# A change to a kernel

A Trainium2 kernel in raw Bass for eight cores. Each change is traced through the code before it is run; then its result is given, and at the end why.

## The inputs

From the reference program:

~~~python
D_MODEL = 2048
BATCH = 8
SEQ = 2048
DEPTH = 1
DEC_BATCH = 8
DEC_SEQ = 64
PAST_LEN = 1024
CHUNK = 64
Q_BLOCK = 128
FOX_HEADS = 12
FOX_HEAD_DIM = 128
FOX_WIDTH = FOX_HEADS * FOX_HEAD_DIM
CONV_WIDTH = 1536
CONV_K = 3
MEM_TOKENS = 256
MEM_HEADS = 4
MEM_HEAD_DIM = 256
MEM_WIDTH = MEM_HEADS * MEM_HEAD_DIM
N_BRANCH = 3
LN_EPS = 1e-5
NEG_INF = -1e30
DN_ALPHA = (2 * DEPTH) ** 0.25
DN_BETA = (8 * DEPTH) ** -0.25
IN_SIZES = (FOX_WIDTH, FOX_WIDTH, FOX_WIDTH, FOX_HEADS, FOX_WIDTH,
            CONV_WIDTH, CONV_WIDTH, CONV_WIDTH, CONV_WIDTH, MEM_WIDTH, MEM_WIDTH)
IN_WIDTH = 4 * FOX_WIDTH + FOX_HEADS + 4 * CONV_WIDTH + 2 * MEM_WIDTH
kernel_name = "fox_shortconv_memxattn_gated_hybrid_step"
def setup_inputs(seed: int = 0) -> dict:
    key = jax.random.key(seed)
    ks = jax.random.split(key, 24)
    f32 = jnp.float32
    L = DEPTH
    def nrm(k, shape, scale):
        return jax.random.normal(k, shape, f32) * scale
    return {
        "x_prompt": nrm(ks[0], (BATCH, SEQ, D_MODEL), 1.0),
        "x_sample": nrm(ks[1], (DEC_BATCH, DEC_SEQ, D_MODEL), 1.0),
        "mem_prompt": nrm(ks[2], (BATCH, MEM_TOKENS, D_MODEL), 1.0),
        "cache_fox_k": nrm(ks[3], (L, DEC_BATCH, PAST_LEN, FOX_HEADS, FOX_HEAD_DIM), 1.0),
        "cache_fox_v": nrm(ks[4], (L, DEC_BATCH, PAST_LEN, FOX_HEADS, FOX_HEAD_DIM), 1.0),
        "cache_fox_logf": jax.nn.log_sigmoid(nrm(ks[5], (L, DEC_BATCH, PAST_LEN, FOX_HEADS), 1.0) + 3.0),
        "state_conv": nrm(ks[6], (L, DEC_BATCH, CONV_K - 1, CONV_WIDTH), 1.0),
        "cache_mem_k": nrm(ks[7], (L, DEC_BATCH, MEM_TOKENS, MEM_HEADS, MEM_HEAD_DIM), 1.0),
        "cache_mem_v": nrm(ks[8], (L, DEC_BATCH, MEM_TOKENS, MEM_HEADS, MEM_HEAD_DIM), 1.0),
        "w_in": nrm(ks[9], (L, D_MODEL, IN_WIDTH), D_MODEL ** -0.5),
        "fox_bf": jnp.linspace(1.0, 4.0, FOX_HEADS)[None, :] + nrm(ks[10], (L, FOX_HEADS), 0.1),
        "conv_w": nrm(ks[11], (L, CONV_K, CONV_WIDTH), CONV_K ** -0.5),
        "conv_b": nrm(ks[12], (L, CONV_WIDTH), 0.01),
        "w_mem_kv": nrm(ks[13], (L, D_MODEL, 2 * MEM_WIDTH), D_MODEL ** -0.5),
        "w_fox_out": nrm(ks[14], (L, FOX_WIDTH, D_MODEL), FOX_WIDTH ** -0.5 * DN_BETA),
        "w_conv_out": nrm(ks[15], (L, CONV_WIDTH, D_MODEL), CONV_WIDTH ** -0.5 * DN_BETA),
        "w_mem_out": nrm(ks[16], (L, MEM_WIDTH, D_MODEL), MEM_WIDTH ** -0.5 * DN_BETA),
        "w_merge": nrm(ks[17], (L, D_MODEL, N_BRANCH * D_MODEL), D_MODEL ** -0.5),
        "b_merge": nrm(ks[18], (L, N_BRANCH * D_MODEL), 0.01),
        "w_o": nrm(ks[19], (L, D_MODEL, D_MODEL), D_MODEL ** -0.5 * DN_BETA),
        "ln_g": 1.0 + nrm(ks[20], (L, D_MODEL), 0.01),
        "ln_b": nrm(ks[21], (L, D_MODEL), 0.01),
    }
~~~

## The kernel

This version passes the check below. Parts that the changes do not touch are left out, as marked.

~~~python
import collections
import heapq
import numpy as np
import ml_dtypes
import concourse.bass as bass
import concourse.mybir as mybir
from concourse.bass_utils import run_bass_kernel_spmd
F32 = mybir.dt.float32
BF16 = mybir.dt.bfloat16
ALU = mybir.AluOpType
AF = mybir.ActivationFunctionType
PE, ACT, DVE, POOL, SP = "pe", "act", "dve", "pool", "sp"
ENGS = [PE, ACT, DVE, POOL, SP]
class Res:
    __slots__ = ("name", "w", "r")
    def __init__(self, name=""):
        self.name = name
        self.w = None
        self.r = {}
# ... lines 20 to 34 left out
class Sched:
# ... lines 36 to 57 left out
    def add(self, eng, fn, reads=(), writes=(), dmasem=None):
        op = Op(eng, fn)
        op.dmasem = dmasem
        for r in reads:
            self._dep(op, r.w)
        for w in writes:
            self._dep(op, w.w)
            for rr in w.r.values():
                self._dep(op, rr)
        if dmasem is not None:
            dmasem.count += 16
        key = dmasem if dmasem is not None else eng
        for r in reads:
            r.r[key] = op
        for w in writes:
            w.w = op
            w.r = {}
        self.ops[eng].append(op)
        return op
    def emit(self, block, es):
# ... lines 78 to 84 left out
        esem = {e: es.enter_context(nc.semaphore("prog_" + e)) for e in [PE, ACT, DVE, POOL]}
        for d in self.dmasems:
            d.sem = es.enter_context(nc.semaphore("dma_" + d.name))
# ... lines 88 to 100 left out
                        engobj.wait_ge(key, v)
                        waited[key] = v
                ins = op.fn(engobj)
                if op.dmasem is not None:
                    ins.then_inc(op.dmasem.sem, 16)
                elif op.marked:
                    ins.then_inc(esem[e], 1)
            if e == SP:
                for d in self.dmasems:
                    if d.count > 0:
                        engobj.wait_ge(d.sem, d.count)
        @block.tensor
        def _(eng):
            run(PE, eng)
        @block.scalar
        def _(eng):
            run(ACT, eng)
        @block.vector
        def _(eng):
            run(DVE, eng)
        @block.gpsimd
        def _(eng):
            run(POOL, eng)
        @block.sync
        def _(eng):
# ... lines 126 to 131 stand in the diff
    return lambda e: e.matmul(out, lhsT=in_, rhs=ident, start=True, stop=True)
def DMA(out, in_, **kw):
    return lambda e: e.dma_start(out=out, in_=in_, **kw)
def ACTF(out, in_, func, bias=None, scale=None):
    kw = {}
    if bias is not None:
        kw["bias"] = bias
    if scale is not None:
        kw["scale"] = scale
    return lambda e: e.activation(out=out, in_=in_, func=func, **kw)
def COPY(out, in_):
    def f(e):
        if hasattr(e, "activation"):
            return e.activation(out=out, in_=in_, func=AF.Copy)
        return e.tensor_copy(out=out, in_=in_)
    return f
def TT(out, in0, in1, op):
    return lambda e: e.tensor_tensor(out=out, in0=in0, in1=in1, op=op)
def TS(out, in0, s1, op0, s2=None, op1=None):
    if op1 is None:
        return lambda e: e.tensor_scalar(out=out, in0=in0, scalar1=s1, scalar2=None, op0=op0)
    return lambda e: e.tensor_scalar(out=out, in0=in0, scalar1=s1, scalar2=s2, op0=op0, op1=op1)
def STT(out, in0, scalar, in1, op0, op1):
    return lambda e: e.scalar_tensor_tensor(out=out, in0=in0, scalar=scalar, in1=in1, op0=op0, op1=op1)
D = 2048
NP = 2048
NS = 64
NT = NP + NS
# ... lines 160 to 168 left out
NB = 352
TB = [(NB * i, NB) for i in range(6)]
LB = 5
# ... lines 172 to 188 left out
IN_SPECS = [
    ("xp", [NP, D], F32), ("xs", [NS, D], F32),
    *[(f"xT{i}", [128, 16, NB], F32) for i in range(6)],
# ... lines 192 to 198 left out
    ("identb", [128, 128], BF16), ("identf", [128, 128], F32), ("onesb", [128, 128], BF16),
# ... lines 200 to 202 left out
class Sb:
# ... lines 204 to 207 left out
    def at(self, off, name, shape, dt, res):
# ... lines 209 to 214 left out
        for (o, e, rl) in self.live:
            if o < off + nb and off < e:
                for r0 in rl:
# ... lines 218 to 220 left out
                    for rr in r0.r.values():
                        inh[("r", k)] = rr
# ... lines 223 to 231 left out
    def tile(self, name, shape, dt, res):
        nb = int(np.prod(shape[1:])) * mybir.dt.size(dt)
        nb = (nb + 63) // 64 * 64
        assert self.top + nb <= self.hi, f"region overflow at {name}: {self.top + nb} > {self.hi}"
        t = self.sb.at(self.top, name, shape, dt, res)
        self.top += nb
        return t
# ... lines 239 to 251 left out
        self.S = S
# ... lines 253 to 256 left out
    def pe(self, fn, ncols, reads, writes):
        self.S.add(PE, fn, reads=reads, writes=writes)
        c = max(ncols, 96) / 2.4 + 3.0
        self.tick(c)
        return c
# ... lines 262 to 276 left out
class Filler:
    def __init__(self):
        self.q = collections.deque()
        self.credit = 0.0
    def add(self, *gens):
        self.q.extend(gens)
# ... lines 283 to 302 left out
def build():
    nc = bass.Bass("TRN2", target_bir_lowering=False)
    I = {n: nc.dram_tensor(n, s, dt, kind="ExternalInput").ap() for (n, s, dt) in IN_SPECS}
    O = {n: nc.dram_tensor(n, s, F32, kind="ExternalOutput").ap() for (n, s) in OUT_SPECS}
# ... lines 307 to 316 left out
    SB = Sb(nc)
    S = Sched(nc)
    E = Em(S)
    bank = nc.alloc_psum_tensor("bank", [128, 8, 512], F32)
    banks = [bank[:, i, :] for i in range(8)]
    bankr = [Res(f"bank{i}") for i in range(8)]
    BK = list(zip(banks, bankr))
    C0 = Region(SB, SB_LO, SB_LO + 6144)
    r_const = Res("const")
    r_c2 = Res("const2")
    identb = C0.tile("identb", [128, 128], BF16, [r_const])
    identf = C0.tile("identf", [128, 128], F32, [r_const])
    onesb = C0.tile("onesb", [128, 128], BF16, [r_const])
    masknegb = C0.tile("masknegb", [128, 128], BF16, [r_const])
    nbf = C0.tile("nbf", [H, 1], F32, [r_const])
    ones1 = C0.tile("ones1", [128, 1], F32, [r_const])
    epsb = C0.tile("epsb", [128, 1], F32, [r_const])
    bm = C0.tile("bm", [128, 48], F32, [r_c2])
    cwT = C0.tile("cwT", [128, 3, 12], F32, [r_c2])
    cbT = C0.tile("cbT", [128, 12], F32, [r_c2])
    sconvT = C0.tile("sconvT", [128, 12, 2], F32, [r_c2])
# ... lines 338 to 348 left out
    r_xT = [[Res(f"xT{b}_{i}") for i in range(4)] for b in range(6)]
    d_xT = [[S.dmasem(f"xT{b}_{i}") for i in range(4)] for b in range(6)]
    xall = SB.at(XT0, "xT", [128, 6, 16, NB], BF16, [r for rs in r_xT for r in rs])
    xT = [xall[:, b, :, :] for b in range(6)]
# ... lines 353 to 391 left out
    def load_next(si):
# ... lines 393 to 398 left out
        dst = t[:, 0:nk, :] if nk else t[:].rearrange("p a b -> p (a b)")
        S.add(POOL, DMA(dst, src), writes=[r], dmasem=d)
# ... lines 401 to 407 left out
    def proj(key, tb, drain, free=False, rq=None):
        t0, n = TB[tb]
        w, rw = W(key)
        bk, rb = PJ.next()
        for k in range(16):
            yield E.pe(MM(bk[:, 0:n], w[:, k, :], xT[tb][:, k, 0:n], k == 0, k == 15), n,
                       [rw, r_xT[tb][k // 4]] + ([rq[k // 4]] if rq else []), [rb])
# ... lines 415 to 454 left out
    def silu(bk, rb, n, dst, rd, exp):
        if not exp:
            S.add(ACT, ACTF(dst, bk[:, 0:n], AF.Silu), reads=[rb], writes=[rd])
# ... lines 458 to 460 left out
        S.add(ACT, ACTF(e[:, 0:n], bk[:, 0:n], AF.Exp, scale=-1.0), reads=[rb], writes=[re])
        S.add(ACT, COPY(g[:, 0:n], bk[:, 0:n]), reads=[rb], writes=[rg])
        def s1():
            S.add(DVE, TS(e[:, 0:n], e[:, 0:n], EMAX, ALU.min, 1.0, ALU.add), reads=[re], writes=[re])
            E.later(0.9, s2)
        def s2():
            S.add(ACT, ACTF(e[:, 0:n], e[:, 0:n], AF.Ln), reads=[re], writes=[re])
            S.add(ACT, ACTF(e[:, 0:n], e[:, 0:n], AF.Exp, scale=-1.0), reads=[re], writes=[re])
            E.later(1.3, s3)
        def s3():
            S.add(DVE, TT(dst, g[:, 0:n], e[:, 0:n], ALU.mult), reads=[rg, re], writes=[rd])
        E.later(0.9, s1)
    def g_k(h, tb, raw=False):
        i = h % 2
        def drain(bk, rb, t0, n):
            t, r = kv32.next()
            S.add(ACT, COPY(t[:, 0:n], bk[:, 0:n]), reads=[rb], writes=[r])
            def f():
                S.add(SP, DMA(O["kT_o"][h, :, t0:t0 + n], t[:, 0:n]), reads=[r], dmasem=d_kv[id(r)])
                S.add(POOL, COPY(kT[i][:, t0:t0 + n], t[:, 0:n]), reads=[r], writes=[r_k[i][tb]])
            E.later(0.7, f)
        return drain if raw else proj(("K", h), tb, drain, tb == LB)
    def g_v(h, tb, raw=False):
        def drain(bk, rb, t0, n):
            t, r = kv32.next()
            S.add(ACT, COPY(t[:, 0:n], bk[:, 0:n]), reads=[rb], writes=[r])
            def f():
                S.add(SP, DMA(O["vT_o"][h, :, t0:t0 + n], t[:, 0:n]), reads=[r], dmasem=d_kv[id(r)])
                S.add(POOL, COPY(vT[:, t0:t0 + n], t[:, 0:n]), reads=[r], writes=[r_vT[tb]])
            E.later(0.7, f)
        return drain if raw else proj(("V", h), tb, drain, tb == LB)
    def g_q(h, tb, raw=False):
        i = h % 2
        def drain(bk, rb, t0, n):
            S.add(ACT, COPY(qT[i][:, t0:t0 + n], bk[:, 0:n]), reads=[rb], writes=[r_q[i][tb]])
# ... lines 496 to 502 left out
    def vtrans(h, g):
        i = h % 2
        ch = range(g * 4, min(g * 4 + 4, 17))
        bk, rb = PJ.next()
        for j, c in enumerate(ch):
            t0, tn = TCH[c]
            yield E.pe(TRM(bk[0:tn, j * 128:(j + 1) * 128], vT[:, t0:t0 + tn], identb[:, :]), 128,
                       [r_vT[b] for b in blks(t0, tn)] + [r_const], [rb])
        if g < 4:
            S.add(ACT, COPY(vb[i][:, g * 4:g * 4 + 4, :], bk[:, :].rearrange("p (a b) -> p a b", b=128)),
                  reads=[rb], writes=[r_v[i][g]])
        else:
            S.add(ACT, COPY(vb[i][0:NS, 16, :], bk[0:NS, 0:128]), reads=[rb], writes=[r_v[i][g]])
# ... lines 516 to 535 left out
    def load_x(b):
        for q in range(4):
            S.add(POOL, DMA(xT[b][:, 4 * q:4 * q + 4, :], I[f"xT{b}"][:, 4 * q:4 * q + 4, :]),
                  writes=[r_xT[b][q]], dmasem=d_xT[b][q])
    r_k0 = [Res(f"k0_{q}") for q in range(4)]
    d_k0 = [S.dmasem(f"k0_{q}") for q in range(4)]
    for q in range(4):
        S.add(POOL, DMA(xT[0][:, 4 * q:4 * q + 4, :], I["xT0"][:, 4 * q:4 * q + 4, :]), writes=[r_xT[0][q]], dmasem=d_xT[0][q])
# ... lines 544 to 556 left out
    for t, n in ((identb, "identb"), (identf, "identf"), (onesb, "onesb"), (masknegb, "masknegb"), (nbf, "fox_bf")):
        S.add(SP, DMA(t[:], I[n]), writes=[r_const], dmasem=dconst)
    S.add(SP, DMA(lcT[:, 0:PAST], I["clfT"]), writes=[r_lc], dmasem=d_lc)
    for t, n in ((bm, "b_merge"), (cwT, "conv_w"), (cbT, "conv_b"), (sconvT, "sconv")):
        S.add(SP, DMA(t[:], I[n]), writes=[r_c2], dmasem=dc2)
    S.add(DVE, lambda e: e.memset(ones1[:], 1.0), writes=[r_const])
    S.add(DVE, lambda e: e.memset(epsb[:], LN_EPS), writes=[r_const])
    S.add(DVE, TS(nbf[:], nbf[:], -1.0, ALU.mult), reads=[r_const], writes=[r_const])
    def SCAN(out, data1, n, init):
        return lambda e: e.tensor_tensor_scan(out=out, data0=ones1[0:H, 0:1].broadcast_to([H, n]), data1=data1,
                                               initial=init, op0=ALU.mult, op1=ALU.add)
    S.add(DVE, SCAN(cumS[:, 0:PAST], lcT[:, 0:PAST], PAST, 0.0), reads=[r_lc, r_const], writes=[r_cus])
# ... lines 569 to 571 left out
    def pro_block(tb, gens):
        t0, n = TB[tb]
        bs = [PPJ.next() for _ in gens]
        for q in range(4):
            for (key, drain), (bk, rb) in zip(gens, bs):
                for k in range(4 * q, 4 * q + 4):
                    if key is None:
                        E.pe(MM(bk[0:H, 0:n], wf[:, k, :], xT[tb][:, k, 0:n], k == 0, k == 15), n, [r_wf, r_xT[tb][q]], [rb])
                    else:
                        w, rw = W(key)
                        E.pe(MM(bk[:, 0:n], w[:, k, :], xT[tb][:, k, 0:n], k == 0, k == 15), n, [rw, r_xT[tb][q]], [rb])
# ... lines 583 to 588 left out
    def drain_f(tb, bk, rb, t0, n):
        t, r = et.next()
        S.add(ACT, ACTF(t[0:H, 0:n], bk[0:H, 0:n], AF.Exp, bias=nbf[:, 0:1], scale=-1.0), reads=[rb, r_const], writes=[r])
        S.add(ACT, ACTF(t[0:H, 0:n], t[0:H, 0:n], AF.Ln, bias=1.0), reads=[r], writes=[r])
# ... lines 593 to 595 left out
        S.add(DVE, SCAN(cumP[:, t0:t0 + np_], logfT[:, t0:t0 + np_], np_, init), reads=[r_lf[tb], r_const, r_cum], writes=[r_cum])
        S.add(SP, DMA(O["lf_o"][:, t0:t0 + n], logfT[:, t0:t0 + n]), reads=[r_lf[tb]], dmasem=d_lf)
        S.add(SP, DMA(cum_scr[:, t0:t0 + np_], cumP[:, t0:t0 + np_]), reads=[r_cum], writes=[r_cscr[tb]], dmasem=d_cs[tb])
        if tb == LB:
            S.add(DVE, SCAN(cumS[:, PAST:PAST + NS], logfT[:, NP:NT], NS, cumS[:, PAST - 1:PAST]),
                  reads=[r_lf[LB], r_const, r_cus], writes=[r_cus])
            S.add(SP, DMA(cum_scr[:, NP:NP + NS], cumS[:, PAST:PAST + NS]), reads=[r_cus], writes=[r_cscr[6]], dmasem=d_cs[6])
    def ncc_group(part):
        bk, rb = PJ.next()
        if part == 0:
            for c in range(8):
                E.pe(TR(bk[:, c * H:(c + 1) * H], cumP[:, c * 128:(c + 1) * 128], identf[0:H, 0:H]), 96, [r_cum, r_const], [rb])
# ... lines 608 to 610 left out
        for c in range(8, 16):
            E.pe(TR(bk[:, c * H:(c + 1) * H], cumP[:, c * 128:(c + 1) * 128], identf[0:H, 0:H]), 96, [r_cum, r_const], [rb])
        for c in range(9):
            n = 128 if c < 8 else NS
            E.pe(TR(bk[0:n, (16 + c) * H:(17 + c) * H], cumS[:, c * 128:c * 128 + n], identf[0:H, 0:H]), 96, [r_cus, r_const], [rb])
# ... lines 616 to 621 left out
    def load_cqb(h, qb):
# ... lines 623 to 633 left out
        def fmask():
            m, rm = cqd.next()
            e[2], e[3] = m, rm
            if qb == 4:
                S.add(POOL, TT(m[0:NS, 0:NS], t[0:NS, :], masknegb[0:NS, 0:NS], ALU.add), reads=[r, r_const], writes=[rm])
            else:
                S.add(POOL, TT(m[:, :].rearrange("p (c q) -> p c q", q=128), t[:, :].rearrange("p (c q) -> p c q", q=128),
                               masknegb[:, :].unsqueeze(1).broadcast_to([128, 4, 128]), ALU.add),
                      reads=[r, r_const], writes=[rm])
# ... lines 643 to 646 left out
    mq_ = collections.deque()
# ... lines 648 to 656 left out
    def qb_end(h, qb, ob, ro, ac, rac, t_on):
        t0, n = QB[qb]
        (hi, rhi), (lo, rlo) = hl.next(), hl.next()
        def f1():
            S.add(POOL, COPY(hi[:, 0:n], ac[:, 0:n]), reads=[rac], writes=[rhi])
            S.add(POOL, TT(lo[:, 0:n], ac[:, 0:n], hi[:, 0:n], ALU.subtract), reads=[rac, rhi], writes=[rlo])
            E.later(2.8, f2)
        def f2():
            bk, rb = PJ.next()
            E.pe(MM(bk[:, 0:n], onesb[:, :], hi[:, 0:n], True, False), n, [rhi, r_const], [rb])
            E.pe(MM(bk[:, 0:n], onesb[:, :], lo[:, 0:n], False, True), n, [rlo, r_const], [rb])
            l, rrl = rl.next()
            S.add(ACT, ACTF(l[:, 0:n], bk[:, 0:n], AF.Ln), reads=[rb], writes=[rrl])
            S.add(ACT, ACTF(l[:, 0:n], l[:, 0:n], AF.Exp, scale=-1.0), reads=[rrl], writes=[rrl])
            E.later(1.6, lambda: f3(l, rrl))
        def f3(l, rrl):
            o, r = on.next()
            S.add(DVE, TT(o[:, 0:n], ob[:, 0:n], l[:, 0:n], ALU.mult), reads=[ro, rrl], writes=[r])
            E.later(0.7, lambda: f4(o, r))
        def f4(o, r):
            a, ra = aob.next()
            for b in blks(t0, n):
                c0, cn = TB[b]
                lo_, hi_ = max(c0, t0), min(c0 + cn, t0 + n)
                S.add(POOL, TT(a[:, lo_ - t0:hi_ - t0], o[:, lo_ - t0:hi_ - t0], sg[b][:, lo_ - c0:hi_ - c0], ALU.mult),
                      reads=[r, r_sg[b]], writes=[ra])
            def f5():
                for p in range(t0 // 704, (t0 + n - 1) // 704 + 1):
                    lo_, hi_ = max(704 * p, t0), min(704 * p + 704, t0 + n)
                    S.add(SP, DMA(a_scr[0][p][:, h, lo_ - 704 * p:hi_ - 704 * p], a[:, lo_ - t0:hi_ - t0]), reads=[ra],
                          writes=[r_as[0][p]], dmasem=d_ao[id(ra)])
# ... lines 688 to 710 left out
    def step(s):
# ... lines 712 to 721 left out
        ob, ro = q.o
# ... lines 723 to 727 left out
        if kc == "A":
            kcT, rk, _, vc, rv, _ = cache[i]
            y, ry = rl.next()
            def pre():
                S.add(DVE, TT(y[:, :].rearrange("p (c q) -> p c q", q=NS),
                              cq[:, 0:NS].unsqueeze(1).broadcast_to([128, 8, NS]),
                              ncc[:, 16:24, h].unsqueeze(2).broadcast_to([128, 8, NS]), ALU.add),
                      reads=[rcq, r_ncc2], writes=[ry])
            pre()
            for c in range(8):
                E.pe(MM(sb[:, c * NS:(c + 1) * NS], kcT[:, c * 128:(c + 1) * 128], qT[i][:, t0:t0 + NS], True, True), NS,
                     [rk] + rq, [rs])
            S.add(DVE, STT(x[:, :], sb[:, :], SCALE, y[:, :], ALU.mult, ALU.add), reads=[rs, ry], writes=[rx])
            E.later(T_EXP, lambda: S.add(ACT, ACTF(p[:, :], x[:, :], AF.Exp), reads=[rx], writes=[rp]))
# ... lines 742 to 744 left out
            def pv():
                for c in range(8):
                    E.pe(MM(ob[:, 0:NS], vc[:, c, :], p[:, c * NS:(c + 1) * NS], c == 0, False), NS, [rv, rp], [ro])
            E.later(T_PV, pv)
            return
        if kc == "B":
            kn, kl, vv, rk, rv, bias, diag = NS, kT[i][:, NP:NT], vb[i][0:NS, 16, :], r_k[i][LB], r_v[i][4], ncc[0:NS, 24, h:h + 1], True
        else:
            kn, kl, vv = 128, kT[i][:, kc * 128:(kc + 1) * 128], vb[i][:, kc, :]
            rk, rv = None, r_v[i][kc // 4]
            bias, diag = ncc[:, kc, h:h + 1], kc >= 4 * qb
        rks = [rk] if rk is not None else [r_k[i][b] for b in blks(kc * 128, 128)]
        E.pe(MM(sb[0:kn, n0:n], kl, qT[i][:, t0 + n0:t0 + n], True, True), nn, rks + rq, [rs])
# ... lines 758 to 763 left out
        E.later(T_EXP, lambda: S.add(ACT, ACTF(p[0:kn, n0:n], x[0:kn, n0:n], AF.Exp, bias=bias),
                                   reads=[rx, r_ncc if kc != "B" and kc < 8 else r_ncc2], writes=[rp]))
        def facc():
# ... lines 767 to 769 left out
            if q.p0 is not None:
                p0, rp0 = q.p0
                q.p0 = None
                if n0 > 0:
                    S.add(DVE, COPY(ac[:, 0:n0], p0[:, 0:n0]), reads=[rp0], writes=[rac])
                S.add(DVE, TT(ac[:, n0:n], p0[:, n0:n], p[:, n0:n], ALU.add), reads=[rp0, rp], writes=[rac])
                return
            S.add(DVE, TT(ac[0:kn, n0:n], ac[0:kn, n0:n], p[0:kn, n0:n], ALU.add), reads=[rac, rp], writes=[rac])
        E.later(T_ACC, facc)
        def pv():
            E.pe(MM(ob[:, n0:n], vv, p[0:kn, n0:n], first, last), nn, [rv, rp], [ro])
        E.later(T_PV, pv)
        if last:
            qb_end(h, qb, ob, ro, ac, rac, T_ACC + 0.8)
# ... lines 784 to 786 left out
    def conv_groups(c, exp):
# ... lines 788 to 790 left out
        S.add(POOL, COPY(u[:, NP + 2:NP + 4], sconvT[:, c, :]), reads=[r_c2], writes=[ru[7]])
        st_ = {}
        for tb in range(6):
            t0, n = TB[tb]
            nr = n if tb < LB else n + 2
            def dC(bk, rb, t0, n):
                t, r = cgr.next()
                st_["cg"] = (t, r)
                S.add(ACT, COPY(t[:, 0:n], bk[:, 0:n]), reads=[rb], writes=[r])
            def dH(bk, rb, t0, n, tb=tb, nr=nr):
                t, r = st_["cg"]
                if tb < LB:
                    S.add(DVE, TT(u[:, 2 + t0:2 + t0 + n], bk[:, 0:n], t[:, 0:n], ALU.mult), reads=[rb, r], writes=[ru[tb]])
                else:
                    S.add(DVE, TT(u[:, 2 + t0:2 + NP], bk[:, 0:PPART], t[:, 0:PPART], ALU.mult), reads=[rb, r], writes=[ru[tb]])
                    S.add(DVE, TT(u[:, 4 + NP:4 + NP + NS], bk[:, PPART:n], t[:, PPART:n], ALU.mult), reads=[rb, r], writes=[ru[tb]])
                y, ry = ctr.next()
                st_["t"] = (y, ry)
                rr = [ru[tb], ru[tb - 1] if tb else ru[6]] + ([ru[7]] if tb == LB else [])
                S.add(DVE, TS(y[:, 0:nr], u[:, t0 + 2:t0 + 2 + nr], cwT[:, 2, c:c + 1], ALU.mult, cbT[:, c:c + 1], ALU.add),
                      reads=rr + [r_c2], writes=[ry])
                for k in (1, 0):
                    S.add(DVE, STT(y[:, 0:nr], u[:, t0 + k:t0 + k + nr], cwT[:, k, c:c + 1], y[:, 0:nr], ALU.mult, ALU.add),
                          reads=rr + [r_c2, ry], writes=[ry])
                if tb == LB:
                    S.add(POOL, COPY(utail[:, c, :], u[:, NP:NP + 2]), reads=[ru[LB]], writes=[r_ut])
                    S.add(POOL, COPY(ustail[:, c, :], u[:, NP + NS + 2:NP + NS + 4]), reads=[ru[LB]], writes=[r_ut])
# ... lines 818 to 821 left out
            def dB(bk, rb, t0, n, tb=tb):
# ... lines 823 to 825 left out
                if tb < LB:
                    S.add(DVE, TT(z[:, 0:n], bk[:, 0:n], y[:, 0:n], ALU.mult), reads=[rb, ry], writes=[rz])
                else:
                    S.add(DVE, TT(z[:, 0:PPART], bk[:, 0:PPART], y[:, 0:PPART], ALU.mult), reads=[rb, ry], writes=[rz])
                    S.add(DVE, TT(z[:, PPART:n], bk[:, PPART:n], y[:, PPART + 2:n + 2], ALU.mult), reads=[rb, ry], writes=[rz])
                def f():
                    a, ra = aob.next()
                    S.add(POOL, TT(a[:, 0:n], z[:, 0:n], g[:, 0:n], ALU.mult), reads=[rz, rg], writes=[ra])
                    E.later(1.2, lambda: S.add(SP, DMA(a_scr[1][tb // 2][:, c, NB * (tb % 2):NB * (tb % 2) + n], a[:, 0:n]), reads=[ra],
                                               writes=[r_as[1][tb // 2]], dmasem=d_ao[id(ra)]))
# ... lines 836 to 907 left out
    XSB = SB_HI - 3 * 3 * 8 * NB * 2
# ... lines 909 to 920 left out
    def memkv(i):
        w, rw = W(("MKV", i))
        bk, rb = PJ.next()
        for k in range(16):
            E.pe(MM(bk[:, 0:MT], w[:, k, :], memT[0][:, k, :], k == 0, k == 15), MT, [rw, r_memT], [rb])
        Wfree(("MKV", i), 1.0)
        t, r = m32.next()
        S.add(ACT, COPY(t[:], bk[:, 0:MT]), reads=[rb], writes=[r])
        def f():
            dst = O["mkT_o"][i] if i < 8 else O["mvT_o"][i - 8]
            S.add(SP, DMA(dst, t[:]), reads=[r], dmasem=d_m32[id(r)])
            if i < 8:
                S.add(DVE, COPY(mkT[0][:, i, :], t[:]), reads=[r], writes=[r_mk[0][i]])
            else:
                S.add(DVE, COPY(mvT[:, i - 8, :], t[:]), reads=[r], writes=[r_mvT[i - 8]])
        E.later(0.4, f)
    def mvtrans(g):
        bk, rb = PJ.next()
        for m in range(2):
            for j in range(2):
                E.pe(TRM(bk[:, (2 * m + j) * 128:(2 * m + j + 1) * 128], mvT[:, 2 * g + j, m * 128:(m + 1) * 128], identb[:, :]),
                     128, [r_mvT[2 * g + j], r_const], [rb])
        S.add(ACT, COPY(mv[0][:, :, 2 * g:2 * g + 2, :], bk[:, :].rearrange("p (a b c) -> p a b c", a=2, b=2)),
              reads=[rb], writes=[r_mv[0][g]])
    for i in list(range(8, 16)) + list(range(8)):
        memkv(i)
        if i < 8 and i % 2 == 1:
            mvtrans(i // 2)
    E.settle()
    mq = []
    for i in range(2):
        rs = [Res(f"mq{i}_{d}") for d in range(2)]
        mq.append((MA.tile("mq", [128, 2, NB], BF16, rs), rs))
    sgm = []
    for i in range(2):
        rs = [Res(f"sgm{i}_{d}") for d in range(2)]
        sgm.append((MA.tile("sgm", [128, 2, NB], F32, rs), rs))
    mpt = MA.ring("mpt", 4, [128, NB], BF16)
    mrl = MA.ring("mrl", 1, [128, NB], F32)
    MB = Region(SB, W0, W0 + 17024)
    mon = MB.ring("mon", 2, [128, NB], F32)
    gx = MB.ring("gx", 2, [128, NB], F32)
    ge = MB.ring("ge", 2, [128, NB], F32)
    aom = MB.ring("aom", 3, [128, NB], BF16)
    d_aom = {id(r): S.dmasem(f"aom{i}") for i, (t, r) in enumerate(aom.items)}
    r_xs = [[Res(f"xs{p}_{i}") for i in range(3)] for p in range(3)]
    xs = [SB.at(XSB + 16896 * p, f"xs{p}", [128, 3, 8, NB], BF16, r_xs[p]) for p in range(3)]
    def xsum(p, i):
        t1, t2, q1, q2 = xT[2 * p], xT[2 * p + 1], r_xT[2 * p], r_xT[2 * p + 1]
# ... lines 970 to 980 stand in the diff
        for d in range(2):
            def dq(bk, rb, t0, n, d=d):
                S.add(ACT, COPY(mq[i][0][:, d, 0:n], bk[:, 0:n]), reads=[rb], writes=[mq[i][1][d]])
            yield from proj(("MQ", h, d), tb, dq, tb == LB)
        for d in range(2):
            def dg(bk, rb, t0, n, d=d):
                silu(bk, rb, n, sgm[i][0][:, d, 0:n], sgm[i][1][d], True)
            yield from proj(("MG", h, d), tb, dg, tb == LB)
    d_as2 = {}
    units = [(h, tb) for h in range(4) for tb in range(6)]
    runall(mproj(0, 0, 0))
    for ui, (h, tb) in enumerate(units):
        i = ui % 2
        t0, n = TB[tb]
        parts = [(0, n, 0)] if tb < LB else [(0, PPART, 0), (PPART, n, 1)]
        pts = []
        for mc in range(2):
            sb, rs = BK[3 + mc]
            for (a, b, s) in parts:
                for dc in range(2):
                    E.pe(MM(sb[:, a:b], mkT[s][:, h * 2 + dc, mc * 128:(mc + 1) * 128], mq[i][0][:, dc, a:b], dc == 0, dc == 1),
                         b - a, [r_mk[s][h * 2 + dc], mq[i][1][dc]], [rs])
            p, rp = mpt.next()
            pts.append((p, rp))
            S.add(ACT, ACTF(p[:, 0:n], sb[:, 0:n], AF.Exp, scale=MSCALE), reads=[rs], writes=[rp])
        if ui + 1 < len(units):
# ... lines 1007 to 1017 stand in the diff
        for dc in range(2):
            ob, ro = BK[5 + dc]
            for (a, b, s) in parts:
                for mc in range(2):
                    E.pe(MM(ob[:, a:b], mv[s][:, mc, h * 2 + dc, :], pts[mc][0][:, a:b], mc == 0, mc == 1),
                         b - a, [r_mv[s][h if s == 0 else mc], pts[mc][1]], [ro])
        l, rrl = mrl.next()
        S.add(ACT, ACTF(l[:, 0:n], bl[:, 0:n], AF.Ln), reads=[rbl], writes=[rrl])
        S.add(ACT, ACTF(l[:, 0:n], l[:, 0:n], AF.Exp, scale=-1.0), reads=[rrl], writes=[rrl])
        def fin(h=h, tb=tb, i=i, n=n, l=l, rrl=rrl):
            for dc in range(2):
                ob, ro = BK[5 + dc]
                o, r = mon.next()
                S.add(DVE, TT(o[:, 0:n], ob[:, 0:n], l[:, 0:n], ALU.mult), reads=[ro, rrl], writes=[r])
                a, ra = aom.next()
                S.add(POOL, TT(a[:, 0:n], o[:, 0:n], sgm[i][0][:, dc, 0:n], ALU.mult), reads=[r, sgm[i][1][dc]], writes=[ra])
                S.add(SP, DMA(a_scr[2][tb // 2][:, h * 2 + dc, NB * (tb % 2):NB * (tb % 2) + n], a[:, 0:n]), reads=[ra],
                      writes=[r_as[2][tb // 2]], dmasem=d_aom[id(ra)])
        E.later(1.2, fin)
    WSO = (W0 + 33408, W0 + 45184)
    ws, r_ws = [], []
    for i in range(2):
        rs = [Res(f"ws{i}_{m}") for m in range(3)]
        r_ws.append(rs)
        ws.append(None)
    def ws_tile(i):
        if ws[i] is None:
            ws[i] = SB.at(WSO[i], f"ws{i}", [128, 3, 8, 128], BF16, r_ws[i])
        return ws[i]
    pairs = []
    for c in range(1, 12):
        pairs.append((("CC", c), ("CH", c)))
        pairs.append((("CG", c), ("CB", c)))
    NCV = len(pairs)
    for u in range(3):
        for j in range(8):
            pairs.append((("WM", u, 2 * j), ("WM", u, 2 * j + 1)))
    NPR = len(pairs)
    order = [(w, p) for w in range(NPR - 2) for p in range(3)] + [(w, p) for p in range(3) for w in (NPR - 2, NPR - 1)]
    def wsum(w, i):
        (a, ra), (b, rb) = W(pairs[w][0]), W(pairs[w][1])
# ... lines 1059 to 1079 stand in the diff
    r_a7 = [Res("a7_0"), Res("a7_1")]
    a7.append((TA.tile("a7_0", [128, 2 * NB], BF16, [r_a7[0]]), r_a7[0]))
    o4b = SB.at(W0 + 39552, "o4b", [128, 4, NB], F32, [r_o4[1]])
    ws_tile(1)
    a7.append((SB.at(W0 + 51328, "a7_1", [128, 2 * NB], BF16, [r_a7[1]]), r_a7[1]))
    a7 = Ring(a7)
    d_a7 = {id(r): S.dmasem(f"a7_{i}") for i, r in enumerate(r_a7)}
    TU = Region(SB, W0, W0 + 17280)
    ur = TU.ring("u", 2, [128, 708], F32)
    yr = TU.ring("y", 4, [128, 708], F32)
    O4C = Ring([(o4a, r_o4[0]), (o4b, r_o4[1])])
    O4G = None
    d_o4 = [S.dmasem(f"o4_{i}") for i in range(3)]
    side = collections.deque()
    def pump(us):
        while side and us > 0:
            tag, cost, fn = side.popleft()
            fn()
            us -= cost
    def flush(tag):
        while side and side[0][0] <= tag:
            side.popleft()[2]()
    flat = lambda t: t[:].rearrange("p a b -> p (a b)")
    ylive = {}
    ulast = [None]
    def cons_a(n, c, p, o, ro):
        f = flat(o)
        def mul():
# ... lines 1108 to 1110 left out
            else:
                pu, rpu = ulast[0]
                S.add(ACT, COPY(u[:, 0:2], pu[:, 704:706]), reads=[rpu], writes=[ru])
            ulast[0] = (u, ru)
            if p < 2:
                S.add(DVE, TT(u[:, 2:706], f[:, 0:704], f[:, 704:1408], ALU.mult), reads=[ro], writes=[ru])
            else:
                S.add(POOL, COPY(u[:, 642:644], sconvT[:, c, :]), reads=[r_c2], writes=[ru])
                S.add(DVE, TT(u[:, 2:642], f[:, 0:640], f[:, 704:1344], ALU.mult), reads=[ro], writes=[ru])
                S.add(DVE, TT(u[:, 644:708], f[:, 640:704], f[:, 1344:1408], ALU.mult), reads=[ro], writes=[ru])
        nr = 704 if p < 2 else 706
        def tap0():
# ... lines 1123 to 1125 left out
            S.add(DVE, TS(y[:, 0:nr], u[:, 2:2 + nr], cwT[:, 2, c:c + 1], ALU.mult, cbT[:, c:c + 1], ALU.add),
                  reads=[ru, r_c2], writes=[ry])
        def tap(k):
            y, ry = ylive[(c, p)]
            u, ru = ulast[0]
            S.add(DVE, STT(y[:, 0:nr], u[:, k:k + nr], cwT[:, k, c:c + 1], y[:, 0:nr], ALU.mult, ALU.add),
                  reads=[ru, r_c2, ry], writes=[ry])
            if k == 0 and p == 2:
                S.add(POOL, COPY(utail[:, c, :], u[:, 640:642]), reads=[ru], writes=[r_ut])
                S.add(POOL, COPY(ustail[:, c, :], u[:, 706:708]), reads=[ru], writes=[r_ut])
        side.append((n, 0.9, mul))
        side.append((n, 0.55, tap0))
        side.append((n, 0.95, lambda: tap(1)))
        side.append((n, 0.95, lambda: tap(0)))
    def cons_b(n, c, p, o, ro):
        f = flat(o)
        S.add(ACT, ACTF(f[:, 0:704], f[:, 0:704], AF.Silu), reads=[ro], writes=[ro])
        def z():
            y, ry = ylive.pop((c, p))
            if p < 2:
                S.add(DVE, TT(f[:, 704:1408], f[:, 704:1408], y[:, 0:704], ALU.mult), reads=[ro, ry], writes=[ro])
            else:
                S.add(DVE, TT(f[:, 704:1344], f[:, 704:1344], y[:, 0:640], ALU.mult), reads=[ro, ry], writes=[ro])
                S.add(DVE, TT(f[:, 1344:1408], f[:, 1344:1408], y[:, 642:706], ALU.mult), reads=[ro, ry], writes=[ro])
            a, ra = a7.next()
            S.add(POOL, TT(a[:], f[:, 704:1408], f[:, 0:704], ALU.mult), reads=[ro], writes=[ra])
# ... lines 1152 to 1189 stand in the diff
            g = w - NCV
            cons_g(n, g // 8, g % 8, p, o, ro, d_o4[r_o4.index(ro)])
        if last_of[w] == n:
            for key in pairs[w]:
                Wfree(key, 0.2)
    def push_sums(n, k):
        for _ in range(k):
            if not sums_todo:
                return
            w, i = sums_todo[0]
            if w >= 2 and n <= last_of[w - 2]:
                return
            sums_todo.popleft()
            side.append((n, 0.65, lambda w=w, i=i: wsum(w, i)))
    for n, (w, p) in enumerate(order):
        i = n % 2
        if first_of[w] == n:
            while sums_todo and sums_todo[0][0] <= w:
                w_, i_ = sums_todo.popleft()
# ... lines 1209 to 1222 stand in the diff
        else:
            if O4G is None:
                flush(n - 1)
                o4c = SB.at(W0 + 11392, "o4c", [128, 4, NB], F32, [r_o4[2]])
                O4G = Ring([(o4c, r_o4[2]), O4C.next(), O4C.next()])
# ... lines 1228 to 1241 stand in the diff
            S.add(SP, DMA(O["cvp_o"], utail[:]), reads=[r_ut], dmasem=d_ut)
            S.add(SP, DMA(O["cvs_o"], ustail[:]), reads=[r_ut], dmasem=d_ut)
        if n == 3 * NCV + 2:
            load_a(2, 0)
        if n == len(order) - 5:
            load_a(0, 0)
            load_a(1, 0)
        if n == len(order) - 3:
            load_a(0, 1)
            load_a(1, 1)
    flush(len(order))
    OU = [(j, p) for p in range(3) for j in (0, 1)] + [(j, p) for j in range(2, 14) for p in range(3)] \
        + [(j, p) for p in range(3) for j in (14, 15)]
    gb_ = []
    for i, off in enumerate([11392, 14208, 17024, 19840, 22656, 25472, 28288]):
        r = Res(f"g{i}")
        gb_.append((SB.at(W0 + off, f"g{i}", [128, 2, NB], F32, [r]), r))
    gr = Ring(gb_)
    d_g = {id(r): S.dmasem(f"g{i}") for i, (t, r) in enumerate(gr.items)}
    TR_ = Region(SB, W0 + 42368, W0 + 53632)
    tr = TR_.ring("tr", 3, [128, 2, NB], F32)
    mbr = TR_.ring("mb", 2, [128, 2 * NB], BF16)
    d_mb = {id(r): S.dmasem(f"mb{i}") for i, (t, r) in enumerate(mbr.items)}
    PAIR = Ring([0, 2, 4, 6])
    gl = {}
# ... lines 1267 to 1304 left out
    def load_x32(tc):
# ... lines 1306 to 1313 left out
        src = I["xp"][t0:t0 + tn, :] if tc < 16 else I["xs"]
        S.add(SP, DMA(t[0:tn, :], src), writes=[r], dmasem=d_x32[id(r)])
    for n, (j, p) in enumerate(OU):
        acc_ = None
        for u in range(3):
            b0 = PAIR.next()
            wo, rwo = W(("WO", u, j))
            at, ra = a_t[(u, p)]
            for hf in range(2):
                for k in range(NCH[u]):
                    E.pe(MM(bank[:, b0 + hf, 0:NB], wo[:, k, :], at[:, k, NB * hf:NB * hf + NB], k == 0, k == NCH[u] - 1), NB,
                         [rwo, ra], [bankr[b0 + hf]])
# ... lines 1326 to 1330 left out
            S.add(DVE, TT(t[:], bank[:, b0:b0 + 2, 0:NB], g[:], ALU.mult), reads=[bankr[b0], bankr[b0 + 1], rg], writes=[r])
            if u == 0:
                acc_ = (t, r)
            elif u == 1:
                S.add(DVE, TT(acc_[0][:], acc_[0][:], t[:], ALU.add), reads=[acc_[1], r], writes=[acc_[1]])
            else:
                mb, rmb = mbr.next()
                S.add(DVE, TT(mb[:], flat(acc_[0]), flat(t), ALU.add), reads=[acc_[1], r], writes=[rmb])
        def out(j=j, p=p, mb=mb, rmb=rmb):
            t0 = 704 * p
            for i in range(t0 // 256, (t0 + 703) // 256 + 1):
                a, b = max(t0, 256 * i), min(t0 + 704, 256 * i + 256)
                S.add(SP, DMA(mb_scr[i][:, j, a - 256 * i:b - 256 * i], mb[:, a - t0:b - t0]), reads=[rmb],
                      writes=[r_mb[j][p]], dmasem=d_mb[id(rmb)])
# ... lines 1345 to 1381 left out
    for tc, (t0, tn) in enumerate(TCH):
# ... lines 1383 to 1388 left out
        def kmm(db, k):
            w, rw = wo_piece(k)
            bk, rb = hb[db]
            E.pe(MM(bk[0:tn, :], mt_[:, k, o0:o0 + tn], w[:, db * 512:(db + 1) * 512], k == 0, k == 15), 512,
# ... lines 1393 to 1411 left out
        S.add(DVE, lambda e, o_=m[0:tn, 0:2], i_=stats[s][0:tn, :, :].rearrange("p a b -> p (a b)"): e.bn_aggr(out=o_, in_=i_),
              reads=[r_stat[s]], writes=[r_stat[s]])
        S.add(ACT, ACTF(m[0:tn, 2:3], m[0:tn, 1:2], AF.Sqrt, bias=epsb[0:tn, 0:1]), reads=[r_stat[s], r_const], writes=[r_stat[s]])
        S.add(DVE, lambda e, o_=m[0:tn, 2:3]: e.reciprocal(out=o_, in_=o_), reads=[r_stat[s]], writes=[r_stat[s]])
        S.add(DVE, STT(m[0:tn, 3:4], m[0:tn, 0:1], -1.0, m[0:tn, 2:3], ALU.mult, ALU.mult), reads=[r_stat[s]], writes=[r_stat[s]])
        dst = O["y_p"][t0:t0 + tn, :] if tc < 16 else O["y_s"]
        if tc < 16:
            S.add(ACT, ACTF(x[0:tn, :], x[0:tn, :], AF.Identity, bias=m[0:tn, 3:4], scale=m[0:tn, 2:3]),
                  reads=[r, r_stat[s]], writes=[r])
            S.add(DVE, TT(x[0:tn, :], x[0:tn, :], lng[0:tn, :], ALU.mult), reads=[r, r_ln[0]], writes=[r])
            S.add(POOL, TT(x[0:tn, :], x[0:tn, :], lnb[0:tn, :], ALU.add), reads=[r, r_ln[1]], writes=[r])
            S.add(SP, DMA(dst, x[0:tn, :]), reads=[r], dmasem=d_yo[id(r)])
        else:
# ... lines 1425 to 1429 left out
            S.add(ACT, ACTF(x[0:tn, c], x[0:tn, c], AF.Identity, bias=m[0:tn, 3:4], scale=m[0:tn, 2:3]),
                  reads=[rp[3], r_stat[s]], writes=[rp[3]])
            S.add(POOL, TT(x[0:tn, c], x[0:tn, c], lng[0:tn, c], ALU.mult), reads=[rp[3], r_ln[0]], writes=[rp[3]])
            S.add(POOL, TT(x[0:tn, c], x[0:tn, c], lnb[0:tn, c], ALU.add), reads=[rp[3], r_ln[1]], writes=[rp[3]])
            for i in range(3):
                c = slice(i * 512, (i + 1) * 512)
                S.add(DVE, STT(x[0:tn, c], x[0:tn, c], m[0:tn, 0:1], lng[0:tn, c], ALU.subtract, ALU.mult),
# ... lines 1437 to 1439 left out
                S.add(SP, DMA(dst[:, c], x[0:tn, c]), reads=[rp[i]], dmasem=d_yo[id(r)])
            S.add(SP, DMA(dst[:, 1536:2048], x[0:tn, 1536:2048]), reads=[rp[3]], dmasem=d_yo[id(r)])
    import contextlib
    es = contextlib.ExitStack()
    with nc.Block() as block:
        S.emit(block, es)
    return nc
def make_in_maps(inputs):
# ... lines 1448 to 1450 left out
    onesb = np.ones((128, 128), dtype=np.float32).astype(ml_dtypes.bfloat16)
# ... lines 1452 to 1461 left out
    shared = {
# ... lines 1463 to 1475 left out
        "identb": identb, "identf": identf, "onesb": onesb, "masknegb": masknegb,
    }
    maps = []
    for b in range(8):
        m = dict(shared)
        m["xp"] = f(inputs["x_prompt"][b])
        m["xs"] = f(inputs["x_sample"][b])
        xa = np.concatenate([m["xp"], m["xs"]], axis=0)
        for i, (t0, n) in enumerate(TB):
            m[f"xT{i}"] = f(xa[t0:t0 + n].T.reshape(16, 128, n).transpose(1, 0, 2))
# ... lines 1486 to 1518 left out
~~~

## The check

Each version is built for the chip and then run in the instruction-level simulator with its race detector on. The run must end, and the outputs must be finite and agree with the reference within bounds. A version can fail by a data race, a semaphore race, a deadlock, NaN or inf, wrong values, a read of memory that it has not written, or a refusal by the build. The simulator fills memory that was never written with NaN and refuses most reads of bytes that still belong to an earlier tile.

## Change 1, to the kernel above

~~~diff
--- before.py
+++ after.py
@@ -126,6 +126,8 @@
             run(SP, eng)
 def MM(out, lhsT, rhs, start, stop):
     return lambda e: e.matmul(out, lhsT=lhsT, rhs=rhs, start=start, stop=stop)
+def MMG(out, lhsT, rhs, start, stop):
+    return lambda e: e.matmul(out, lhsT=lhsT, rhs=rhs, start=start, stop=stop, skip_group_check=True)
 def TR(out, in_, ident):
     return lambda e: e.transpose(out=out, in_=in_, identity=ident)
 def TRM(out, in_, ident):
@@ -970,11 +972,10 @@
         b11, b12, b21, b22 = t1[:, 0:8, :], t2[:, 0:8, :], t1[:, 8:16, :], t2[:, 8:16, :]
         r11, r12, r21, r22 = q1[0:2], q2[0:2], q1[2:4], q2[2:4]
         o, x, y, op, rd, wr = (
-            (xs[p][:, 0, :, :], b11, b22, ALU.add, r11 + r22, [r_xs[p][0]]),
-            (xs[p][:, 1, :, :], b11, b12, ALU.add, r11 + r12, [r_xs[p][1]]),
-            (xs[p][:, 2, :, :], b21, b22, ALU.add, r21 + r22, [r_xs[p][2]]),
-            (b12, b12, b22, ALU.subtract, r12 + r22, r12),
-            (b21, b21, b11, ALU.subtract, r21 + r11, r21),
+            (xs[p][:, 0, :, :], b22, b12, ALU.subtract, r22 + r12, [r_xs[p][0]]),
+            (b12, b12, b11, ALU.subtract, r12 + r11, r12),
+            (xs[p][:, 1, :, :], b22, b12, ALU.subtract, r22 + r12, [r_xs[p][1]]),
+            (xs[p][:, 2, :, :], b21, xs[p][:, 1, :, :], ALU.subtract, r21 + [r_xs[p][1]], [r_xs[p][2]]),
         )[i]
         S.add(DVE, TT(o, x, y, op), reads=rd, writes=wr)
     def mproj(h, tb, i):
@@ -1007,11 +1008,11 @@
             runall(mproj(units[ui + 1][0], units[ui + 1][1], 1 - i))
         else:
             E.settle()
-        if 4 <= ui < 13:
-            xsum((ui - 4) // 3, (ui - 4) % 3)
+        if 4 <= ui < 7:
+            xsum(ui - 4, 0)
         if ui in (18, 20, 22):
-            xsum((ui - 18) // 2, 3)
-            xsum((ui - 18) // 2, 4)
+            for m in (1, 2, 3):
+                xsum((ui - 18) // 2, m)
         bl, rbl = BK[7]
         for mc in range(2):
             E.pe(MM(bl[:, 0:n], onesb[:, :], pts[mc][0][:, 0:n], mc == 0, mc == 1), n, [pts[mc][1], r_const], [rbl])
@@ -1059,21 +1060,20 @@
         t, rt = ws_tile(w % 2), r_ws[w % 2]
         a11, a12, a21, a22 = a[:, 0:8, :], a[:, 8:16, :], b[:, 0:8, :], b[:, 8:16, :]
         o, x, y, op, rd, wr = (
-            (t[:, 2, :, :], a11, a12, ALU.add, [ra], [rt[2]]),
-            (t[:, 1, :, :], a21, a22, ALU.add, [rb], [rt[1]]),
-            (t[:, 0, :, :], a11, a22, ALU.add, [ra, rb], [rt[0]]),
-            (a12, a12, a22, ALU.subtract, [ra, rb], [ra]),
-            (a21, a21, a11, ALU.subtract, [ra, rb], [rb]),
+            (t[:, 0, :, :], a21, a22, ALU.add, [rb], [rt[0]]),
+            (a21, a11, a21, ALU.subtract, [ra, rb], [rb]),
+            (t[:, 1, :, :], a22, a21, ALU.subtract, [rb], [rt[1]]),
+            (t[:, 2, :, :], a12, t[:, 1, :, :], ALU.subtract, [ra, rt[1]], [rt[2]]),
         )[i]
         S.add(DVE, TT(o, x, y, op), reads=rd, writes=wr)
-    for i in range(5):
+    for i in range(4):
         wsum(0, i)
     E.settle()
-    r_t = [Res("t52_0"), Res("t52_1")]
-    r_s = Res("s2")
+    for i in (2, 5):
+        E.pe(MM(bank[:, i, 0:NB], onesb[:, :], xT[0][:, 0, :], True, True), NB, [r_const, r_xT[0][0]], [bankr[i]])
+    r_t = [Res("es0"), Res("es1")]
     TA = Region(SB, W0 + 17280, W0 + 33408)
-    t52 = [TA.tile(f"t52_{i}", [128, 2, NB], F32, [r_t[i]]) for i in range(2)]
-    s2 = TA.tile("s2", [128, 2, NB], F32, [r_s])
+    es_ = [TA.tile(f"es{i}", [128, NB], F32, [r_t[i]]) for i in range(2)]
     r_o4 = [Res(f"o4_{i}") for i in range(3)]
     o4a = TA.tile("o4a", [128, 4, NB], F32, [r_o4[0]])
     a7 = []
@@ -1152,38 +1152,38 @@
             E.later(2.5, lambda: S.add(SP, DMA(a_scr[1][p][:, c, :], a[:]), reads=[ra], writes=[r_as[1][p]], dmasem=d_a7[id(ra)]))
         side.append((n, 0.9, z))
     def cons_g(n, u, j, p, o, ro, d):
-        f = flat(o)
         def sg():
             for i in range(2):
                 col = u * 16 + 2 * j + i
-                S.add(ACT, ACTF(f[:, 704 * i:704 * i + 704], f[:, 704 * i:704 * i + 704], AF.Sigmoid, bias=bm[:, col:col + 1]),
+                S.add(ACT, ACTF(o[:, 2 * i + 1, :], o[:, 2 * i + 1, :], AF.Sigmoid, bias=bm[:, col:col + 1]),
                       reads=[ro, r_c2], writes=[ro])
             S.add(SP, DMA(g_scr[u][j][p], o[:]), reads=[ro], writes=[r_gs[u][j][p]], dmasem=d)
         side.append((n, 0.0, sg))
-    def s_mm(lhs, rl_, rhs, rr, bi):
+    def s_mm(lhs, rl_, rhs, rr, bi, fresh):
         for k in range(8):
-            E.pe(MM(bank[:, bi, 0:NB], lhs[:, k, :], rhs[:, k, :], k == 0, k == 7), NB, rl_ + rr, [bankr[bi]])
+            E.pe(MMG(bank[:, bi, 0:NB], lhs[:, k, :], rhs[:, k, :], fresh and k == 0, k == 7), NB, rl_ + rr, [bankr[bi]])
+    def s_copy(dst, rd, bi):
+        S.add(ACT, COPY(dst, bank[:, bi, 0:NB]), reads=[bankr[bi]], writes=[rd])
     def s_prods(w, p):
         (a, ra), (b, rb) = W(pairs[w][0]), W(pairs[w][1])
         t, rt = ws[w % 2], r_ws[w % 2]
         t1, t2, q1, q2 = xT[2 * p], xT[2 * p + 1], r_xT[2 * p], r_xT[2 * p + 1]
         return {
-            1: (t[:, 0, :, :], [rt[0]], xs[p][:, 0, :, :], [r_xs[p][0]]),
-            2: (t[:, 1, :, :], [rt[1]], t1[:, 0:8, :], q1[0:2]),
-            3: (a[:, 0:8, :], [ra], t2[:, 0:8, :], q2[0:2]),
-            4: (b[:, 8:16, :], [rb], t1[:, 8:16, :], q1[2:4]),
-            5: (t[:, 2, :, :], [rt[2]], t2[:, 8:16, :], q2[2:4]),
-            6: (b[:, 0:8, :], [rb], xs[p][:, 1, :, :], [r_xs[p][1]]),
-            7: (a[:, 8:16, :], [ra], xs[p][:, 2, :, :], [r_xs[p][2]]),
+            1: (a[:, 0:8, :], [ra], t1[:, 0:8, :], q1[0:2]),
+            2: (a[:, 8:16, :], [ra], t1[:, 8:16, :], q1[2:4]),
+            3: (t[:, 2, :, :], [rt[2]], t2[:, 8:16, :], q2[2:4]),
+            4: (b[:, 8:16, :], [rb], xs[p][:, 2, :, :], [r_xs[p][2]]),
+            5: (t[:, 0, :, :], [rt[0]], t2[:, 0:8, :], q2[0:2]),
+            6: (t[:, 1, :, :], [rt[1]], xs[p][:, 1, :, :], [r_xs[p][1]]),
+            7: (b[:, 0:8, :], [rb], xs[p][:, 0, :, :], [r_xs[p][0]]),
         }
     last_of = {w: max(n for n, (w_, p_) in enumerate(order) if w_ == w) for w in range(NPR)}
     first_of = {w: min(n for n, (w_, p_) in enumerate(order) if w_ == w) for w in range(NPR)}
     o4_of = {}
-    sums_todo = collections.deque((w, i) for w in range(1, NPR) for i in range(5))
+    sums_todo = collections.deque((w, i) for w in range(1, NPR) for i in range(4))
     def final(n):
         w, p = order[n]
         o, ro = o4_of.pop(n)
-        S.add(DVE, TT(o[:, 0:4:3, :], bank[:, 4:6, 0:NB], s2[:], ALU.add), reads=[bankr[4], bankr[5], r_s], writes=[ro])
         if w < NCV:
             (cons_a if w % 2 == 0 else cons_b)(n, 1 + w // 2, p, o, ro)
         else:
@@ -1209,14 +1209,25 @@
                 side.append((n, 0.65, lambda w=w_, i=i_: wsum(w, i)))
             flush(n)
         m = s_prods(w, p)
-        s_mm(*m[5], 0)
-        pump(1.1)
-        s_mm(*m[2], 1)
-        S.add(ACT, COPY(t52[i][:], bank[:, 0:2, 0:NB]), reads=[bankr[0], bankr[1]], writes=[r_t[i]])
+        ba, be, bb = (0, 1, 2) if n % 2 == 0 else (3, 4, 5)
+        es1, r_e = es_[i], r_t[i]
+        def out(c, bi):
+            if w < NCV:
+                s_copy(o[:, 2 * c, :], ro, bi)
+            else:
+                col = 2 * (w - NCV) + c
+                S.add(ACT, ACTF(o[:, 2 * c, :], bank[:, bi, 0:NB], AF.Sigmoid, bias=bm[:, col:col + 1]),
+                      reads=[bankr[bi], r_c2], writes=[ro])
+        s_mm(*m[1], ba, True)
+        s_copy(bank[:, bb, 0:NB], bankr[bb], ba)
         pump(1.2)
-        s_mm(*m[4], 2)
+        s_mm(*m[5], be, True)
+        s_copy(es1[:], r_e, be)
         pump(1.2)
-        s_mm(*m[3], 3)
+        s_mm(*m[6], bb, False)
+        s_copy(bank[:, be, 0:NB], bankr[be], bb)
+        pump(1.2)
+        s_mm(*m[2], ba, False)
         if w < NCV:
             flush(n - 2)
             o, ro = O4C.next()
@@ -1228,14 +1239,17 @@
             flush(n - 3)
             o, ro = O4G.next()
         o4_of[n] = (o, ro)
-        S.add(DVE, TT(s2[:], bank[:, 2:4, 0:NB], t52[i][:], ALU.subtract), reads=[bankr[2], bankr[3], r_t[i]], writes=[r_s])
-        S.add(DVE, TT(o[:, 1:3, :], bank[:, 3:1:-1, 0:NB], t52[i][:], ALU.add), reads=[bankr[2], bankr[3], r_t[i]], writes=[ro])
-        s_mm(*m[1], 6)
-        S.add(DVE, TT(s2[:], bank[:, 6:7, 0:NB].broadcast_to([128, 2, NB]), s2[:], ALU.add), reads=[bankr[6], r_s], writes=[r_s])
-        s_mm(*m[7], 4)
+        out(0, ba)
+        pump(1.2)
+        s_mm(*m[7], bb, False)
+        s_copy(bank[:, ba, 0:NB], bankr[ba], bb)
         push_sums(n, 2)
+        s_mm(*m[3], be, False)
+        S.add(DVE, TT(o[:, 1:4:2, :], bank[:, be:bb + 1, 0:NB], es1[:].unsqueeze(1).broadcast_to([128, 2, NB]), ALU.add),
+              reads=[r_e], writes=[ro, bankr[be], bankr[bb]])
         pump(1.0)
-        s_mm(*m[6], 5)
+        s_mm(*m[4], ba, False)
+        out(1, ba)
         final(n)
         if n == 3 * NCV + 1:
             d_ut = S.dmasem("utail")
~~~

### Trace

1. The diff, hunk by hunk.
- `MMG`: a matmul with `skip_group_check=True`.
- `xsum`: four terms; writes `xs[p]` slots 0 to 2 and, in place, `b12` (`xT[2p+1][:, 0:8]`).
- Call sites: term 0 at ui 4, 5, 6; terms 1 to 3 at ui 18, 20, 22.
- `wsum`: four terms into `ws` slots 0 to 2, in place on `a21`; priming matmuls into banks 2 and 5; `es_` replaces `t52` and `s2` in `TA`.
- `cons_g`: sigmoid on `o[:, 1]` and `o[:, 3]` only; `s_mm` gains `fresh`; `s_copy`; new product table; the DVE add in `final` is removed.
- Main loop: banks (0,1,2) or (3,4,5) by parity, ScalarE copies from bank to bank, and `out`.
- Loop tail: one DVE add into `o[:, 1:4:2]` that lists two banks under `writes`.

2. When are the x terms formed? Unit ui projects `units[ui + 1]`, and ui+1 = 18..23 is h=3, tb=0..5. At ui=18 `mproj(3, 1)` runs before `xsum(0, 1)` overwrites `xT[1][:, 0:8]`; that is the last projection on block 1. ui=20 projects tb=3 and then alters `xT[3]`; ui=22 does so for tb=5. `writes=r12` makes the DVE wait for those PE readers. Term 0 runs at ui 4..6, before the in-place change, so `xs0 = B22 - B12` holds original values. Then `b12 = B12 - B11 = T1`, `xs1 = B22 - T1 = T2`, `xs2 = B21 - T2`. `b21` now stays intact, which product 2 needs.

3. Weight terms. `t0 = A21 + A22 = S1` comes first, then `a21 = A11 - A21 = S3` in place. `t1 = A22 - S3 = A21 + A22 - A11 = S2`, and `t2 = A12 - S2 = S4`. The order 0..3 is kept by the deques `sums_todo` and `side`, and term 1 writes `rb` after term 0 read it. `a11`, `a12` and `a22` stay original. With `push_sums(n, 2)` the four terms are queued within two trips, and the `first_of` block with `flush(n)` catches any remainder. The guard `n <= last_of[w - 2]` still protects `ws[w % 2]`.

4. Products: P1 = A11·B11, P2 = A12·B21, P3 = S4·B22, P4 = A22·(B21 - T2), P5 = S1·T1, P6 = S2·T2, P7 = S3·(B22 - B12). The loop forms:
- `o[:,0]` = P1 + P2 = C11.
- `bb` = P1 + P6, copied to `be`; then `bb` gains P7, copied to `ba`.
- `o[:,1]` = `be` + `es1` = P1 + P6 + P3 + P5.
- `o[:,3]` = `bb` + `es1` = P1 + P6 + P7 + P5.
- `o[:,2]` = P1 + P6 + P7 + P4.

A scalar test with A = [[1,2],[3,4]] and B = [[5,6],[7,8]] gives S1=7, S3=-2, S2=6, S4=-4, T1=1, T2=7. So P1=5, P2=14, P3=-32, P4=0, P5=7, P6=42, P7=-4. The outputs are 19, 22, 50 and 43, against the true C11=19, C12=22, C22=50, C21=43. The layout is `o[0..3]` = C11, C12, C21, C22. In the old code `o[1]` was P3 + P5 of the classical scheme, also C12, so `flat(o)` keeps its meaning.

5. Do the seeded accumulations add? The Trainium skill, page "PSUM — Partial Sum Buffer", states that ScalarE writes leave the written-bits alone. A matmul without the first flag adds where the bit is set, and a first-flag matmul clears the bits of its whole bank on the quadrants it writes.
- Trip n=0: `ba`=0 gets `fresh` P1, which sets columns 0:352 on 128 partitions. P2 and P4 then add there, P4 onto the ScalarE copy.
- `be`=1 gets `fresh` P5, is overwritten by the copy, and P3 adds.
- `bb`=2 never gets a start in the loop. The priming `MM(bank[:, i, 0:NB], onesb, xT[0][:, 0, :], True, True)` sets exactly columns 0:352 there.
- Trip n=1 uses 3, 4, 5, and bank 5 is primed likewise. `E.settle()` precedes the priming, and `writes=[bankr[5]]` waits for the readers in `fin`.
- With NCV = 22 and NPR = 46, the last trip is n=137, odd, banks 3, 4, 5. No printed line inside the loop starts a group in bank 2 or 5, so their bits are still set.

Lines 393 to 401 and `Wfree` are partly left out; no matmul appears in the printed parts.

6. Ordering on each bank, trip n=0. `s_copy(bank bb, bankr[bb], ba)` reads `bankr[0]` and writes `bankr[2]`. P6 writes `bankr[2]` and so waits for that copy. The copy of P5 to `es1` reads `bankr[1]`; the next copy writes `bankr[1]` after it. P2 writes `bankr[0]` and waits for the first copy's read. `out(0, ba)` reads bank 0, the copy of `bb` into it follows, and P4 waits for that write. The body of `_dep` is left out, so its handling of same-engine pairs is not visible; each such pair is declared through its `Res`.

7. Two engines on one bank? ScalarE copies bank 2 into bank 0 and the DVE then reads banks 1 and 2. The same PSUM page counts read against read from two engines as a collision. The line `writes=[ro, bankr[be], bankr[bb]]` makes `add` wait for `w.w` (P3 and P7) and for every reader, the ScalarE copy included. On trip n=2 the copy into bank 2 and P5 into bank 1 wait for this DVE op as last writer. That closes the conflict. Bank 0 at n=2: `fresh` P1 waits for `out(1, ba)` of n=0 as a reader.

8. Operand legality. `bank[:, be:bb + 1, 0:NB]` is banks 1:3 or 4:6, shape [128, 2, 352], matching `o[:, 1:4:2, :]` and the broadcast `es1`. Only one input is from PSUM. The ScalarE copies write fp32 into PSUM, a 4-byte type, with source and destination in different banks. The priming matmul has bf16 on both operands. What the builder does with `skip_group_check` the Trainium skill does not say.

9. Writers before readers. `es1` is written by `s_copy` under `r_e` each trip before the DVE reads it; at n+2 the write waits for that read. `o` is bound by `O4C.next()` or `O4G.next()` before `out(0, ba)` is called. All four slots of `o` are written under `ro` before `final(n)`. `TA` shrinks from 3×2816 to 2×1408 bytes, so `o4a` and `a7_0` move down inside the region, and `SB.at` passes on earlier readers.

10. Sigmoid and bias. With g = w - NCV, `col = 2g + c = 16(g//8) + 2(g%8) + c`, equal to `u*16 + 2*j + i`. For w=45: 46 and 47, inside `bm[128, 48]`. Slots 0 and 2 are activated in `out`, slots 1 and 3 in `sg`, each once. The DMA to `g_scr` reads `ro` after them.

11. Precision. S2, S4, T2 and `xs2` are chained bf16 sums, with up to three roundings against one before. The error on these projections grows by a small factor, and the bounds are not printed.

12. Weighing. No certain fault was met. Possible ones, in order: a refusal tied to `skip_group_check` or to matmuls without start, then rounding beyond the bound. The riskiest new access is the accumulation into `bb` onto a ScalarE seed, closed by the priming loop `for i in (2, 5)`. The forecast is a pass.

Verdict before the run: it passes the check (chance of passing: 80 in 100).

### Result

The version passed the check. It also gave the right result on a Trainium2 chip.

## Why change 1 passed

A near version failed with a data race:

~~~text
PsumBankConflict: PSUM bank conflict (core 0): DVE READ(bank) and the earlier Activation READ(bank) both use PSUM bank 2, partitions 0-31, and nothing orders them: the earlier instruction is Activation instruction #1591 and engine DVE is only synchronized with Activation instructions through #1590.
Prior Instruction I-26897 : ACT Activation out=[dt.float32@bank_set:[[4096, 128], [1, 352]]] in=[dt.float32@bank_set+1024:[[4096, 128], [1, 352]], 0, 1, 0] func=ActivationFunctionType.Copy  update:S[prog_act]++1
[cut]
~~~

From that version to this one:

~~~diff
--- before.py
+++ after.py
@@ -1247,5 +1247,5 @@
         s_mm(*m[3], be, False)
         S.add(DVE, TT(o[:, 1:4:2, :], bank[:, be:bb + 1, 0:NB], es1[:].unsqueeze(1).broadcast_to([128, 2, NB]), ALU.add),
-              reads=[bankr[be], bankr[bb], r_e], writes=[ro])
+              reads=[r_e], writes=[ro, bankr[be], bankr[bb]])
         pump(1.0)
         s_mm(*m[4], ba, False)
~~~

The weak place is bank `bb`, which two engines read in one trip. ScalarE reads it in `s_copy(bank[:, ba, 0:NB], bankr[ba], bb)`, and the DVE add then reads `bank[:, be:bb + 1, 0:NB]`.

The rule comes from the Trainium skill, page "PSUM — Partial Sum Buffer": two engines on one bank and quadrant collide, read against read included. The message agrees. In the code, `add` orders a read only after `r.w`, but orders a write after `w.w` and every entry of `w.r`. So `writes=[ro, bankr[be], bankr[bb]]` makes the DVE wait for the ScalarE copy.

In the near version's hunk the banks stand under `reads`, and that wait is gone. I-26897 reads `bank_set+1024`, which is bank 2 (1024 / 512), and writes at offset 0, bank 0. That is this copy on an even trip. The DVE was synchronized only through #1590, likely `out(0, ba)` by way of `ro`. Before the change ScalarE read `bank[:, 0:2, 0:NB]` in this loop and the DVE read other banks, so plain reads sufficed.

The accumulation onto the ScalarE seed in `bb` rests on `for i in (2, 5)`, which sets the written-bits; a version without it was not run.

The trace in hindsight. Step 7 decided it: it named the ScalarE copy and the DVE add on bank 2 and the `writes` list that orders them, the pair in the near version's message. Step 12 ranked the seeded accumulation as the riskiest access, not this one. The scalar test of step 4 has P4 = 0, so it left the sign of P4 unchecked; the sign is right. Steps 5, 6 and 9 rested partly on left-out lines (`load_next`, `Wfree`, `_dep`, `SB.at`). The pass settles the doubts of steps 8, 11 and 12: the build accepts `skip_group_check=True`, and the chained bf16 sums stay within the bounds.

To carry over. When a change makes ScalarE and the DVE read the same PSUM bank, check that the dependency tracker orders the two reads; one that orders a read only after the last writer leaves them free to collide. When a matmul adds onto a ScalarE seed without a start flag, find the matmul that set the written-bits of those columns.
